# A change to a kernel

A Trainium2 kernel in raw Bass. Each change is traced through the code before it is run; then its result is given, and at the end why.

## The inputs

From the reference program:

~~~python
D_MODEL = 1024
BATCH = 1
SEQ = 2048
DEPTH = 2
DEC_BATCH = 8
DEC_SEQ = 1
PAST_LEN = 8192
PAGE_SIZE = 128
MIX_WIDTH = D_MODEL
A_HEADS = 8
A_HEAD_DIM = MIX_WIDTH // 2 // A_HEADS
A_WIDTH = A_HEADS * A_HEAD_DIM
Q_BLOCK = 128
B_GROUPS = 8
B_WIDTH = MIX_WIDTH - A_WIDTH
B_GROUP_DIM = B_WIDTH // B_GROUPS
B_CHUNK = 128
C_HEADS = 4
C_WIDTH = MIX_WIDTH
C_HEAD_DIM = C_WIDTH // C_HEADS
C_CHUNK = 128
CONV_W = 4
N_ATTN_LAYERS = (DEPTH + 1) // 2
N_MLSTM_LAYERS = DEPTH // 2
EVEN_COLS = 4 * A_WIDTH + A_HEADS + 3 * B_WIDTH
ODD_COLS = 3 * C_WIDTH + 2 * C_HEADS
EPS = 1e-6
kernel_name = "fox_gmlp_mlstm_hybrid_step"
F32 = jnp.float32
~~~

The reference program's inputs, by name, type and shape:

~~~text
x_prompt: float32 [1, 2048, 1024]
x_sample: float32 [8, 1, 1024]
cache_k: float32 [1, 640, 128, 8, 64]
cache_v: float32 [1, 640, 128, 8, 64]
cache_logf: float32 [1, 640, 128, 8]
state_c: float32 [1, 8, 4, 256, 256]
state_n: float32 [1, 8, 4, 256]
state_m: float32 [1, 8, 4]
state_conv: float32 [1, 8, 3, 1024]
page_table: int32 [8, 64]
norm_g: float32 [2, 1024]
final_g: float32 [1024]
even_w_in: float32 [1, 1024, 3592]
even_b_f: float32 [1, 8]
gmlp_ln_g: float32 [1, 512]
gmlp_ln_b: float32 [1, 512]
gmlp_w_s: float32 [1, 8, 128, 128]
gmlp_b_s: float32 [1, 8, 128]
even_w_out: float32 [1, 1024, 1024]
odd_w_in: float32 [1, 1024, 3080]
odd_b_i: float32 [1, 4]
odd_b_f: float32 [1, 4]
conv_w: float32 [1, 4, 1024]
conv_b: float32 [1, 1024]
mlstm_w_q: float32 [1, 4, 256, 256]
mlstm_w_k: float32 [1, 4, 256, 256]
mlstm_w_v: float32 [1, 4, 256, 256]
mlstm_norm_g: float32 [1, 1024]
mlstm_skip: float32 [1, 1024]
odd_w_out: float32 [1, 1024, 1024]
~~~

## The kernel

This version passes the check below. Parts that the changes do not touch are left out, as marked.

~~~python
import concourse.bass as bass
from concourse import mybir
from contextlib import ExitStack
F32 = mybir.dt.float32
BF16 = mybir.dt.bfloat16
I32 = mybir.dt.int32
ALU = mybir.AluOpType
ACT = mybir.ActivationFunctionType
AX = mybir.AxisListType
P = 128
D = 1024
KC = D // P
SEQ = 2048
NT = SEQ // P
NB = 8
PAGES = 64
N_PHYS = 640
AH, AD = 8, 64
AW = AH * AD
BW = 512
BG = 8
CH, CD = 4, 256
CW = CH * CD
EVEN_COLS = 4 * AW + AH + 3 * BW
ODD_COLS = 3 * CW + 2 * CH
# ... lines 26 to 29 left out
LEAD = 2
def wait_stage(eng, stage, tile, back=0, per_tile=1, nth=None):
    nth = per_tile if nth is None else nth
    eng.wait_ge(stage, (tile + (LEAD - back)) * per_tile + nth)
def wait_dma(eng, stage, tile, back=0, dmas=1):
    eng.wait_ge(stage, (tile + (LEAD + 1 - back)) * (16 * dmas))
class Chain:
    def __init__(self, sem, names):
        self.sem, self.names = sem, names
# ... lines 39 to 42 left out
class Scope:
    def __init__(self, nc, stack, tag):
        self.nc, self.stack, self.tag, self.taken = nc, stack, tag, []
        stack.callback(self.close)
    def close(self):
        if self.taken:
# ... lines 49 to 56 stand in the diff
        self.taken.append(self.nc.alloc_semaphore(name=f"{self.tag}_{name}"))
        return self.taken[-1]
    def sems(self, names):
        return {n: self.sem(n) for n in names.split()}
def even_project(nc, io, keep):
    with ExitStack() as stack:
# ... lines 63 to 65 left out
        xT = [s.sb(f"xT{i}", [P, KC, P]) for i in range(2)]
        g_row = s.sb("g_row", [P, D])
# ... lines 68 to 77 left out
        ssq = s.sb("ssq", [P, 1])
# ... lines 79 to 88 left out
        PJ = [s.ps(f"PJ{i}") for i in range(4)]
        MX = s.ps("MX")
        SM = s.ps("SM")
        BANK = {"vb": PJ[0], "u": PJ[1], "zb": PJ[2], "za": PJ[3], "q": PJ[0], "k": PJ[1], "v": PJ[2]}
        SBANK = {"vb": PJ[0], "u": PJ[1], "zb": PJ[2], "za": PJ[3], "q": TR[0], "k": TR[1], "v": MX}
        w_s_in = xT[1]
        SROW = {"vb": 0, "u": 32, "zb": 64, "za": 96, "q": 0, "k": 32, "v": 64}
        zb_raw = xT[1][0:NB, 0:4, :].rearrange("p k n -> p (k n)")
        za_raw = xT[1][0:NB, 4:8, :].rearrange("p k n -> p (k n)")
        with ExitStack() as st2:
            s2 = Scope(nc, st2, "ep0")
            loads = s2.sems("x vec ws pages")
            w_in = [s2.sem(f"w{k}") for k in range(KC)]
            const = s2.sem("const")
# ... lines 103 to 106 left out
            xs = x_in[0][0:NB, :]
# ... lines 108 to 117 left out
                sp.wait_ge(step.sem, step.names.index("gates") + 1)
# ... lines 119 to 160 left out
            def _(act):
# ... lines 162 to 179 left out
                part = lambda name: SBANK[name][SROW[name]:SROW[name] + NB, :]
# ... lines 181 to 190 left out
            def _(dve):
# ... lines 192 to 210 left out
                wide = lambda ap: ap[:].unsqueeze(2).to_broadcast([NB, BG, 64])
# ... lines 212 to 244 left out
        with ExitStack() as st2:
            s2 = Scope(nc, st2, "ep1")
            ld = s2.sems("x0 x1 qb0 qb1 kp0 kp1 kp2 kp3")
# ... lines 248 to 351 left out
            def _(dve):
# ... lines 353 to 366 left out
                def body(t, pair, r, last):
# ... lines 368 to 374 left out
                    def total(g):
# ... lines 376 to 378 left out
                        first = r * 32 + 2 * g
                        dst = keep["scores"][:, bass.ds(pair, 1), :, first:first + 2].rearrange("p a h g -> p (a g) h")
# ... lines 381 to 430 left out
            def _(pe):
# ... lines 432 to 440 left out
                def body(t, pair, r, last):
                    def project(name, bank_users):
                        for stage, back in bank_users:
                            wait_stage(pe, st[stage], t, back=back)
                        for k in range(KC):
                            op = nc.tensor.matmul(BANK[name][:], xT[r][:, k, :], w[:, k, COL[name]:COL[name] + 512], start=k == 0, stop=k == KC - 1)
                        op.then_inc(st[f"p_{name}"], 1)
# ... lines 448 to 467 left out
def decode_softmax(nc, io, keep):
    HG = AH * PAGES
    with ExitStack() as st:
# ... lines 471 to 476 left out
        pz, sz = s.sb("pz", [P, NT * AH]), s.sb("sz", [NB, AH])
# ... lines 478 to 486 left out
        B = [s.ps(f"B{i}") for i in range(8)]
# ... lines 488 to 499 left out
        heads = lambda ap: ap.rearrange("p (n g) -> p n g", g=PAGES)
# ... lines 501 to 523 left out
        def _(act):
# ... lines 525 to 532 left out
            def copy_out(i):
                act.wait_ge(turned, i + 1)
                for h in range(2):
                    dst = lf[:, 2 * i:2 * i + 2, 256 * h:256 * h + 256].rearrange("p b (h g) -> p h b g", h=4)
# ... lines 537 to 616 left out
                    nc.tensor.matmul(B[b][:], keep["after"][:], lf[:, b, :], start=True, stop=False)
# ... lines 618 to 635 left out
def attend(nc, io, keep):
    with ExitStack() as st:
        s = Scope(nc, st, "at")
        w_out, w_in = keep["w_out"], keep["w_out_in"]
        HP = AH // 2
        GR = SEQ // 512
# ... lines 642 to 650 stand in the diff
        stage = [s.sb(f"stage{i}", [P, AW]) for i in range(4)]
        xh = [s.sb(f"xh{i}", [P, 512]) for i in range(2)]
        vpage = [s.sb(f"vpage{i}", [P, 2, AW]) for i in range(RING)]
        acc = s.sb("acc", [P, 2, AW])
        rc = s.sb("rc", [P, 512])
        mT = [s.sb(f"mT{i}", [P, 512], BF16) for i in range(2)]
        cT = s.sb("cT", [P, SEQ], BF16)
# ... lines 658 to 669 left out
        O, Z, Y, T = (s.ps(n) for n in "OZYT")
        const, c_const = s.sem("const"), s.sem("c_const")
# ... lines 672 to 680 left out
        k_scored, exped, used = s.sem("k_scored"), s.sem("exped"), s.sem("used")
        turned, evac = s.sem("turned"), s.sem("evac")
        o_free, z_free, inverted, gated = s.sem("o_free"), s.sem("z_free"), s.sem("inverted"), s.sem("gated")
        projected, h_ready = s.sem("projected"), s.sem("h_ready")
# ... lines 685 to 695 stand in the diff
            qi, b = divmod(n - first[u], u // HP + 1)
            return u, qi, b, 512 if b < u // HP else (qi + 1) * P
        def slot2(i):
            u = unit_of[i]
            j = i - first[u]
            lo = P * max(0, j - 4 * (u // HP))
# ... lines 702 to 789 left out
        loads = [e for e, (kind, _, _) in enumerate(turns) if kind in "kqx"]
# ... lines 791 to 798 left out
        early = sum(e < t_end[0] for e in loads)
        first_in = [s.sem(f"first_in{n}") for n in range(early)]
        def stage_in(eng, n):
            kind, t, half = turns[loads[n]]
            landed = first_in[n] if n < early else staged[n % 4]
            if n >= 4:
                eng.wait_ge(turned, loads[n - 4] + 1)
# ... lines 806 to 816 left out
        def _(sp):
# ... lines 818 to 821 left out
            for k in fetch:
# ... lines 823 to 826 left out
                        sp.wait_ge(turned, d_turn[before // 32] + 1)
# ... lines 828 to 833 stand in the diff
            nc.gpsimd.memset(pc[:], 0.0).then_inc(c_const, 1)
# ... lines 835 to 839 left out
            for hh in range(2):
                rows = slice(64 * hh, 64 * hh + 64)
                for half in range(2):
                    nc.gpsimd.affine_select(out=m_qk[rows, half, :], in_=m_qk[rows, half, :], compare_op=ALU.is_ge, fill=NEG,
                                            base=-64 * half, pattern=[[1, P]], channel_multiplier=-1).then_inc(const, 1)
                    nc.gpsimd.affine_select(out=m_kq[rows, half, :], in_=m_kq[rows, half, :], compare_op=ALU.is_ge, fill=NEG,
                                            base=64 * half, pattern=[[-1, P]], channel_multiplier=1).then_inc(const, 1)
# ... lines 847 to 884 left out
        def _(act):
            def evacuate(e):
                kind, a, half = turns[e]
                T = t_bank(e)
# ... lines 889 to 897 left out
                else:
# ... lines 899 to 901 left out
                    if kind == "k":
                        dst = KT[:, :, a * P:(a + 1) * P]
                    else:
                        dst = yB[:, :, at] if half else yA[(a // 4) % 2][:, :, at]
                    nc.scalar.activation(dst, T[:].rearrange("p (k n) -> p k n", k=4), ACT.Copy).then_inc(evac, 1)
            def exp(i):
                u, j, lo, n = slot2(i)
# ... lines 909 to 914 left out
            def invert(u):
                act.wait_ge(used, 2 * first[u + 1])
# ... lines 917 to 921 left out
            def scale_page(k, j):
                act.wait_ge(vp_in[slot_of[k]], 32 * (use_no[k] + 1))
                for h in range(AH):
                    part = vpage[slot_of[k]][:, j, h * AD:(h + 1) * AD]
# ... lines 926 to 930 left out
            for i in range(STEPS):
                if i > 1 and i - 1 == first[unit_of[i - 1]]:
# ... lines 933 to 935 left out
                    evacuate(e)
# ... lines 937 to 942 stand in the diff
                for k, j in scale_at[i]:
                    scale_page(k, j)
            for e in range(t_end[STEPS + TAIL], TE):
# ... lines 946 to 1042 left out
        def _(pe):
            halves = (slice(0, 64), slice(64, 128))
            def turn(e):
                kind, a, half = turns[e]
                T = t_bank(e)
# ... lines 1048 to 1097 left out
            def score_keys(i):
                u, j, lo, n = slot2(i)
# ... lines 1100 to 1115 left out
            def product(i):
                u, j, lo, n = slot2(i)
# ... lines 1118 to 1131 left out
            def project(y):
                t, m = y // 2, y % 2
                g = t // 4
                if y == 0:
                    pe.wait_ge(w_in, 16 * KC)
                if y % 8 == 0:
                    pe.wait_ge(gated, HP * (g + 1))
                    pe.wait_ge(evac, x_turn[4 * g + 3, 1] + 1)
                    if g == GR - 1:
                        pe.wait_ge(exped, 2 * STEPS)
                        pe.wait_ge(maxed, STEPS)
                need = y if y <= 8 * (GR - 1) else max(8 * (GR - 1) + 1, y - 3)
                if need:
                    pe.wait_ge(h_ready, need)
                for k in range(KC):
                    op = nc.tensor.matmul(y_bank(y), (yA[g % 2] if k < HP else yB)[:, k % HP, (t % 4) * P:(t % 4 + 1) * P], w_out[:, k, 512 * m:512 * m + 512], start=k == 0, stop=k == KC - 1)
                op.then_inc(projected, 1)
# ... lines 1149 to 1182 left out
        with ExitStack() as st2:
# ... lines 1184 to 1189 left out
            rows, xs, vs, own = yA[0][0:NB, 0:2, :].rearrange("p a n -> p (a n)"), yA[1][0:NB, 0:2, :].rearrange("p a n -> p (a n)"), stage[0][0:NB, :], stage[1][0:NB, :]
# ... lines 1191 to 1209 left out
            def _(dve):
# ... lines 1211 to 1226 left out
                nc.vector.tensor_tensor(v3(own), v3(own), total.unsqueeze(2).to_broadcast([NB, AH, AD]), ALU.mult).then_inc(step.sem, 1)
                step.wait(dve, "gate")
                nc.vector.scalar_tensor_tensor(rows[:, 0:AW], own, 0.5, rows[:, 0:AW], ALU.mult, ALU.mult).then_inc(step.sem, 1)
                step.wait(dve, "residual")
                nc.vector.tensor_tensor(xs[:, 0:512], xs[:, 0:512], S1[0:NB, 0, :], ALU.add)
                nc.vector.tensor_tensor(xs[:, 512:D], xs[:, 512:D], moved, ALU.add).then_inc(step.sem, 1)
            @block.tensor
            def _(pe):
# ... lines 1235 to 1243 left out
                step.wait(pe, "project")
# ... lines 1245 to 1248 left out
                op.then_inc(step.sem, 1)
# ... lines 1250 to 1269 stand in the diff
            th = s2.sb("th", [P, KC, P])
            G = wq
            uT = s2.sb("uT", [P, KC, P])
            kw = s2.sb("kw", [P, CW])
            va = s2.sb("va", [P, CH, A1])
            state = s2.sb("state", [P, CH, 2, A1])
            sz, tho = s2.sb("sz", [P, D]), s2.sb("tho", [P, D])
# ... lines 1277 to 1279 left out
            skx = s2.sb("skx", [P, D])
            ssq, msq, rstd = (s2.sb(n, [P, 1]) for n in ("ssq", "msq", "rstd"))
# ... lines 1282 to 1288 left out
            M = s2.sb("M", [CH, P])
# ... lines 1290 to 1296 stand in the diff
            y_stored = s2.sem("y_stored")
            last_out = s2.sem("last_out")
            q = s2.sems("ssq msq rstd xn "
                        "p_xT p_xc p_z p_g p_o p_cum p_u p_v p_skip p_gT p_M p_S p_inter p_intra p_c "
                        "a_xT a_xc a_th a_cv0 a_z a_abs a_e a_ln a_o a_u a_kw a_v a_w a_dd a_inter "
                        "d_cv0 d_cv1 d_cv2 d_cv carried d_sz d_g8 d_lf d_bb d_gg d_M d_ml d_dd d_wlh d_m d_skip d_sm d_num "
                        "d_den d_den2 d_dinv d_hc d_st d_mv d_var d_hn d_A d_B d_E d_y d_c rs4")
# ... lines 1304 to 1311 stand in the diff
                with eng.Fori(1, NT - 1) as t:
                    body(t)
                body(NT - 1, last=True)
            def begin(eng, names):
                for n in names.split():
# ... lines 1317 to 1333 stand in the diff
                        sp.dma_start(x[:], io["h1"][bass.ds((t + 1) * P, P), :]).then_inc(ld["x"], 16)
                    else:
                        with nc.allow_non_contiguous_dma(reason="small outputs"):
                            wait_stage(sp, q["a_xc"], t)
                            for c in range(KC):
                                sp.dma_start(io["conv_prompt"][:, c * P:(c + 1) * P].rearrange("j p -> p j"), xcT[:, c, P:P + 3]).then_inc(last_out, 16)
# ... lines 1340 to 1342 left out
                            sp.dma_start(io["n_prompt"].rearrange("o (h c p) -> p (o h) c", p=P, c=2), state[:, :, :, CD]).then_inc(last_out, 16)
                        sp.dma_start(io["c_prompt"].rearrange("(h c p) v -> p (h c) v", p=P, c=2), state[:, :, :, 0:CD].rearrange("p h c v -> p (h c) v")).then_inc(last_out, 16)
                    wait_stage(sp, q["d_y"], t)
                    sp.dma_start(io["y2"][bass.ds(t * P, P), :], sz[:]).then_inc(y_stored, 16)
# ... lines 1347 to 1350 left out
            def _(pool):
                begin(pool, "rstd rs4")
                nc.gpsimd.memset(xcT[:, :, 0:3], 0.0).then_inc(const, 1)
                nc.gpsimd.memset(state[:], 0.0).then_inc(const, 1)
                nc.gpsimd.memset(va[:, :, CD:A1], 1.0).then_inc(const, 1)
# ... lines 1356 to 1358 left out
                nc.gpsimd.memset(sel[:], 0.0).then_inc(const, 1)
# ... lines 1360 to 1373 stand in the diff
                    wait_stage(pool, q["d_var"], t)
                    wait_stage(pool, q["d_hn"], t, back=1)
                    nc.gpsimd.tensor_tensor(rs4[:], var4[:], keep["minus_half"][:].to_broadcast([P, CH]), ALU.pow).then_inc(q["rs4"], 1)
# ... lines 1377 to 1391 stand in the diff
                    wait_stage(act, q["msq"], t, back=1)
                    nc.scalar.activation(skx[:], x[:], ACT.Square, accum_out=ssq[:]).then_inc(q["ssq"], 1)
                def turn_out(t):
                    wait_stage(act, q["p_xT"], t)
                    wait_stage(act, q["p_o"], t, back=1)
# ... lines 1397 to 1415 stand in the diff
                    wait_stage(act, q["d_lf"], t, back=1)
# ... lines 1417 to 1428 left out
                    op.then_inc(q["a_xc"], 1)
                    wait_stage(act, q["a_xc"], t)
                    wait_stage(act, q["p_S"], t, back=1)
                    for c in range(KC):
                        op = nc.scalar.activation(cv[:, c, :], xcT[:, c, 3:P + 3], ACT.Identity, bias=cb[:, c:c + 1], scale=cw[:, c, 3:4])
# ... lines 1434 to 1439 stand in the diff
                    wait_dma(act, y_stored, t, back=1)
                    for m in range(2):
                        op = nc.scalar.activation(sz[:, 512 * m:512 * m + 512], B[6 + m][:], ACT.Tanh, scale=0.5)
                    op.then_inc(q["a_z"], 1)
                    wait_stage(act, q["p_o"], t)
# ... lines 1445 to 1479 left out
                for n in range(8):
                    act.wait_ge(c_made, 8)
                    nc.scalar.activation(state[:, n // 2, n % 2, :], B[n][:, 0:A1], ACT.Copy).then_inc(c_ready, 1)
            @block.vector
# ... lines 1484 to 1491 stand in the diff
                    nc.vector.tensor_scalar(msq[:], ssq[:], 1.0 / D, EPS, ALU.mult, ALU.add).then_inc(q["msq"], 1)
                def normed(t):
                    wait_stage(dve, q["rstd"], t)
# ... lines 1495 to 1500 stand in the diff
                        op.then_inc(q[stage], 1)
                        wait_stage(dve, q[stage], t)
                    wait_stage(dve, q["p_g"], t)
                    small("d_g8", nc.vector.tensor_tensor(g8[:], B[2][:, 0:8], b_if[:], ALU.add))
# ... lines 1505 to 1583 left out
                    small("d_B", nc.vector.tensor_tensor(inter[:, :, 0:CD], inter[:, :, 0:CD], ngh[:].rearrange("p (h v) -> p h v", h=CH), ALU.mult))
                    small("d_E", nc.vector.tensor_tensor(inter[:, :, 0:CD], inter[:, :, 0:CD], skx[:].rearrange("p (h v) -> p h v", h=CH), ALU.add))
                    sz4 = sz[:].rearrange("p (h v) -> p h v", h=CH)
                    small("d_y", nc.vector.scalar_tensor_tensor(sz4, inter[:, :, 0:CD], 0.5, sz4, ALU.mult, ALU.mult))
                tiles(dve, body)
# ... lines 1589 to 1651 stand in the diff
                    op.then_inc(q["p_v"], 1)
# ... lines 1653 to 1690 left out
                    for n in range(8):
# ... lines 1692 to 1696 left out
                        nc.tensor.matmul(B[UPD[n]][:, 0:A1], kw[:, h * CD + c * P:h * CD + (c + 1) * P], va[:, h, :], start=True, stop=True).then_inc(q["p_c"], 1)
                tiles(pe, body)
                wait_stage(pe, q["d_c"], NT - 1, per_tile=8)
                for n in range(8):
                    h, e = n // 2, n % 2
                    for c in range(2):
                        op = nc.tensor.matmul(B[n][:, 0:A1], wk[:, h, c, e * P:(e + 1) * P], state[:, h, c, :], start=c == 0, stop=c == 1)
# ... lines 1704 to 1710 stand in the diff
            qTm = s2.sb("qTm", [P, KC, NB, NB])
            eye = s2.sb("eye", [P, NB, NB])
            fresh = [s2.sb(f"fresh{i}", [P, 2 * CD]) for i in range(3)]
            ad = s2.sb("ad", [NB, NB, CH])
            a_bc = s2.sb("a_bc", [P, NB * CH])
            wkT = s2.sb("wkT", [P, KC * NB])
            ssq, msq, rstd = (s2.sb(n, [P, 1]) for n in ("ssq", "msq", "rstd"))
            g8 = s2.sb("g8", [NB, 8])
            e4, lf, m4, pr, mt, qk, qn, smw, den, dinv, var4, rs4 = (s2.sb(n, [NB, CH]) for n in (
                "e4", "lf", "m4", "pr", "mt", "qk", "qn", "smw", "den", "dinv", "var4", "rs4"))
# ... lines 1721 to 1728 stand in the diff
            v_bc = [buf[:, i, :] for i in range(2)]
            n = xs
            kw, tmp, th = tap[:, 1, :], tap[:, 2, :], tap[:, 3, :]
            STRIP = (32, 64, 0, 0, 96, 32)
            BANK = (B[1], B[2], B[3], B[6], B[4], B[5])
            QKV = (0, 32, 64)
            T, O = (B[4], B[5]), (B[6], B[7])
            xload, load, nload, stored, eyed, wq_in = (s2.sem(i) for i in ("xload", "load", "nload", "stored", "eyed", "wq_in"))
            tap_made, tap_added = s2.sem("tap_made"), s2.sem("tap_added")
            c_in = [s2.sem(f"c_in{i}") for i in range(SLOTS)]
            c_out = [s2.sem(f"c_out{i}") for i in range(SLOTS)]
            conv_put, v_put, v_in = s2.sem("conv_put"), s2.sem("v_put"), [s2.sem(f"v_in{i}") for i in range(2)]
            read, crossed, updated = (s2.sem(i) for i in ("read", "crossed", "updated"))
            w_f = [s2.sem(f"w_f{k}") for k in range(KC)]
# ... lines 1743 to 1749 left out
            gate = Chain(s2.sem("gate"), "sz g8 abs exp ln lf prior mt dd edd".split())
            done = lambda name: step.names.index(name) + 1
            h4 = lambda ap: ap.rearrange("p (h v) -> p h v", h=CH)
            wide = lambda ap: ap.unsqueeze(2).to_broadcast([NB, CH, CD])
# ... lines 1754 to 1761 left out
            def _(sp):
                sp.dma_start(xs[:], io["h1_sample"]).then_inc(xload, 16)
                sp.dma_start(wq[:], io["w_q"].rearrange("h (c p) e -> p h c e", p=P)).then_inc(wq_in, 16)
                sp.dma_start(buf[0:NB, :, :], io["state_conv"]).then_inc(load, 16)
                for j in range(4):
                    sp.dma_start(tap[:, j, :], io["conv_w"][j, :].partition_broadcast(NB)).then_inc(load, 16)
                sp.dma_start(acc[:], io["conv_b"].partition_broadcast(NB)).then_inc(load, 16)
                sp.dma_start(m4[:], io["state_m"]).then_inc(load, 16)
                sp.wait_ge(step.sem, done("turn"))
# ... lines 1771 to 1777 stand in the diff
                        sp.wait_ge(turned, t - 1)
                    sp.dma_start(y[t % 2], io["y2"][t * P:(t + 1) * P, :]).then_inc(y_in[t % 2], 16)
                def residual(t):
                    if t >= 2:
                        sp.wait_ge(squared, t - 1)
                    if t < NT:
                        sp.dma_start(hr[t % 2], io["h1"][t * P:(t + 1) * P, :]).then_inc(h_in[t % 2], 16)
# ... lines 1785 to 1788 left out
                sp.dma_start(C[0], state[0]).then_inc(c_in[0], 16)
                sp.dma_start(g_final, io["final_g"].partition_broadcast(P)).then_inc(g_in, 16)
                gated(1)
                residual(1)
                sp.wait_ge(step.sem, done("gates"))
                sp.wait_ge(load, 16 * 7)
                sp.dma_start(io["conv_sample"][:, 0:2, :], buf[0:NB, 1:3, :]).then_inc(conv_put, 16)
                sp.dma_start(io["conv_sample"][:, 2, :], xc[:]).then_inc(conv_put, 16)
                sp.dma_start(C[1], state[1]).then_inc(c_in[1], 16)
# ... lines 1798 to 1832 left out
            def _(act):
# ... lines 1834 to 1838 left out
                part = lambda j: BANK[j][STRIP[j]:STRIP[j] + NB, :]
# ... lines 1840 to 1894 left out
                        act.wait_ge(step.sem, done("wkT"))
# ... lines 1896 to 1927 left out
            def _(dve):
# ... lines 1929 to 1974 left out
                    do("wk", lambda: V.tensor_tensor(h4(kw), h4(ks[:]), wide(dd[:, 0:4]), ALU.mult))
# ... lines 1976 to 1983 left out
                    do("wkT", lambda: V.tensor_copy(wkT[:], B[0][:, KC * NB:2 * KC * NB]))
# ... lines 1985 to 2016 left out
                    do("B", lambda: V.tensor_tensor(qs[:], qs[:], ngh[0:NB, :], ALU.mult))
# ... lines 2018 to 2020 left out
                def tile(t):
# ... lines 2022 to 2036 left out
                    V.tensor_scalar(msq[0:c, :], ssq[0:c, :], 1.0 / D, EPS, ALU.mult, ALU.add).then_inc(averaged, 1)
# ... lines 2038 to 2052 left out
            def _(pe):
                ident8 = keep["ident"][0:NB, 0:NB]
                step.wait(pe, "turn")
                for k in range(KC):
                    op = nc.tensor.transpose(B[0][:, k * NB:(k + 1) * NB], xs[:, k * P:(k + 1) * P], ident8)
                op.then_inc(step.sem, 1)
                step.wait(pe, "proj1")
# ... lines 2060 to 2071 stand in the diff
                        pe.wait_ge(yT_ready, t)
                    if t < NT:
# ... lines 2074 to 2081 left out
                def project(t):
                    pe.wait_ge(yT_ready, t + 1)
                    if t == NT:
# ... lines 2085 to 2091 stand in the diff
                    for m in range(2):
                        if t:
                            pe.wait_ge(summed, 2 * t - 1 + m)
# ... lines 2095 to 2101 stand in the diff
                    if b == 0:
# ... lines 2103 to 2108 left out
                    if b == NB - 1:
                        pe.wait_ge(step.sem, done("a_bc"))
                        pe.wait_ge(read, NB)
                        pe.sem_inc(step.sem, 1)
# ... lines 2113 to 2143 left out
def build(nc, ins, outs):
    def scratch(name, shape):
        return nc.dram_tensor(f"scratch_{name}", shape, F32, kind="Internal").ap()
    io = {
        "x_prompt": ins["x_prompt"].rearrange("a s d -> (a s) d"),
        "x_sample": ins["x_sample"].rearrange("b a d -> (b a) d"),
        "cache_k": ins["cache_k"].rearrange("l n p h d -> (l n p) (h d)"),
        "cache_v": ins["cache_v"].rearrange("l n p h d -> (l n p) (h d)"),
        "cache_logf": ins["cache_logf"].rearrange("l n p h -> (l n) (p h)"),
# ... lines 2153 to 2187 left out
    with ExitStack() as stack:
        g = Scope(nc, stack, "g")
        keep = {
# ... lines 2191 to 2194 left out
            "half": g.sb("half", [P, 1]),
            "fg": g.sb("fg", [P, NT, AH]), "negc": g.sb("negc", [P, NT, AH]),
# ... lines 2197 to 2202 stand in the diff
            layer0_out = Scope(nc, layer0, "g1")
            keep["w_out"], keep["w_out_in"] = layer0_out.sb("w_out", [P, KC, D]), layer0_out.sem("w_out_in")
            decode_softmax(nc, io, keep)
            attend(nc, io, keep)
        mlstm(nc, io, keep)
_INS = ['x_prompt', 'x_sample', 'cache_k', 'cache_v', 'cache_logf', 'state_c', 'state_n', 'state_m', 'state_conv', 'page_table',
        'norm_g', 'final_g', 'even_w_in', 'even_b_f', 'gmlp_ln_g', 'gmlp_ln_b', 'gmlp_w_s', 'gmlp_b_s', 'even_w_out',
        'odd_w_in', 'odd_b_i', 'odd_b_f', 'conv_w', 'conv_b', 'mlstm_w_q', 'mlstm_w_k', 'mlstm_w_v', 'mlstm_norm_g',
        'mlstm_skip', 'odd_w_out']
# ... lines 2212 to 2228 left out
    for name, shape in _OUTS:
# ... lines 2230 to 2233 left out
~~~

## The check

Each version is built for the chip and then run in the instruction-level simulator with its race detector on. The run must end, and the outputs must be finite and agree with the reference within bounds. A version can fail by a data race, a semaphore race, a deadlock, NaN or inf, wrong values, a read of memory that it has not written, or a refusal by the build. The simulator fills memory that was never written with NaN and refuses most reads of bytes that still belong to an earlier tile.

## Change 1, to the kernel above

~~~diff
--- before.py
+++ after.py
@@ -49,8 +49,8 @@
             self.nc.all_engine_barrier()
             self.nc.clear_and_free_semaphores(self.taken)
             self.nc.all_engine_barrier()
-    def sb(self, name, shape, dt=F32):
-        return self.stack.enter_context(self.nc.sbuf_tensor(f"{self.tag}_{name}", shape, dt))
+    def sb(self, name, shape, dt=F32, side="left"):
+        return self.stack.enter_context(self.nc.sbuf_tensor(f"{self.tag}_{name}", shape, dt, side=side))
     def ps(self, name, shape=(P, 512), dt=F32):
         return self.stack.enter_context(self.nc.psum_tensor(f"{self.tag}_{name}", list(shape), dt))
     def sem(self, name):
@@ -642,9 +642,9 @@
         UN = GR * HP
         RING = 5
         OWN = 2
-        KT = s.sb("KT", [P, HP, SEQ])
-        QT = [s.sb(f"QT{i}", [P, 512]) for i in range(3)]
-        V = s.sb("V", [P, NT, AW])
+        KT = s.sb("KT", [P, HP, SEQ], side="right")
+        V = s.sb("V", [P, NT, AW], side="right")
+        QT = [s.sb(f"QT{i}", [P, 512], side="right") for i in range(3)]
         yA = [s.sb(f"yA{i}", [P, HP, 512]) for i in range(2)]
         yB = s.sb("yB", [P, KC - HP, 512])
         PT = [s.sb(f"PT{i}", [P, 2, 512]) for i in range(3)]
@@ -685,11 +685,13 @@
         weighed, scaled, added = s.sem("weighed"), s.sem("scaled"), s.sem("added")
         def count(u):
             return 4 * (u // HP + 1)
+        soon = keep["early"]
         first = [0]
         for u in range(UN):
             first.append(first[-1] + count(u))
         STEPS = first[UN]
         TAIL = 8
+        USED_ALL = 2 * STEPS
         unit_of = [u for u in range(UN) for _ in range(count(u))]
         def slot1(n):
             u = unit_of[n]
@@ -828,6 +830,18 @@
                 for j in range(2):
                     page = sp.value_load(pages[k // 32:k // 32 + 1, 2 * (k % 32) + j:2 * (k % 32) + j + 1], min_val=0, max_val=N_PHYS - 1)
                     sp.dma_start(vpage[slot_of[k]][:, j, :], io["cache_v"][bass.ds(page * P, P), :]).then_inc(vp_in[slot_of[k]], 16)
+            sp.wait_ge(used, USED_ALL)
+            sp.dma_start(QT[1][:], io["h1"][0:P, 0:512]).then_inc(soon["x"], 16)
+            sp.dma_start(QT[0][:], io["h1"][0:P, 512:D]).then_inc(soon["x"], 16)
+            sp.dma_start(KT[:, 3, 0:D], io["norm_g"][1, :].partition_broadcast(P)).then_inc(soon["g_row"], 16)
+            with nc.allow_non_contiguous_dma(reason="gates are eight wide, convolution weights by channel"):
+                sp.dma_start(QT[2][:, 400:464].rearrange("p (k c) -> p k c", k=KC), io["odd_w_in"][:, 3 * CW:3 * CW + 8].rearrange("(k p) c -> p k c", p=P)).then_inc(soon["gates"], 16)
+                sp.dma_start(QT[2][:, 464:468], io["odd_b_i"].partition_broadcast(P)).then_inc(soon["small"], 16)
+                sp.dma_start(QT[2][:, 468:472], io["odd_b_f"].partition_broadcast(P)).then_inc(soon["small"], 16)
+                sp.dma_start(QT[2][:, 472:480], io["conv_b"].rearrange("(c p) -> p c", p=P)).then_inc(soon["small"], 16)
+                for j in range(4):
+                    sp.dma_start(QT[2][:, 480:512].rearrange("p (k j) -> p k j", k=KC)[:, :, j], io["conv_w"][j, :].rearrange("(c p) -> p c", p=P)).then_inc(soon["small"], 16)
+            sp.dma_start(KT[:, 3, D:2 * D], io["norm_c"].partition_broadcast(P)).then_inc(soon["small"], 16)
         @block.gpsimd
         def _(pool):
             nc.gpsimd.memset(cpc, 0.0).then_inc(c_const, 1)
@@ -937,6 +951,10 @@
                 for k, j in scale_at[i]:
                     scale_page(k, j)
             invert(UN - 1)
+            for n, name in enumerate(("w_q", "w_k", "w_v")):
+                act.dma_start(KT[:, n, :].rearrange("p (h c e) -> p h c e", h=CH, c=2), io[name].rearrange("h (c p) e -> p h c e", p=P)).then_inc(soon["heads"], 16)
+            for k in range(KC):
+                act.dma_start(V[:, 2 * k:2 * k + 2, :].rearrange("p t c -> p (t c)"), io["odd_w_in"][k * P:(k + 1) * P, 0:CW]).then_inc(soon["first"], 16)
             for i in range(STEPS, STEPS + TAIL):
                 for e in range(t_end[i], t_end[i + 1]):
                     evacuate(e)
@@ -1250,20 +1268,24 @@
 def mlstm(nc, io, keep):
     with ExitStack() as st:
         s = Scope(nc, st, "ml")
-        w = s.sb("w", [P, KC, ODD_COLS])
-        wq, wk, wv = (s.sb(n, [P, CH, 2, CD]) for n in ("wq", "wk", "wv"))
-        g_row, ngh, skiph = (s.sb(n, [P, D]) for n in ("g_row", "ngh", "skiph"))
-        cw = s.sb("cw", [P, KC, 4])
-        cb = s.sb("cb", [P, KC])
-        b_if = s.sb("b_if", [P, 2 * CH])
+        ngh, g_row = (s.sb(n, [P, D], side="right") for n in ("ngh", "g_row"))
+        wv, wk, wq = (s.sb(n, [P, CH, 2, CD], side="right") for n in ("wv", "wk", "wq"))
+        w_xc = s.sb("w_xc", [P, KC, CW], side="right")
+        x = s.sb("x", [P, D], side="right")
+        cw = s.sb("cw", [P, KC, 4], side="right")
+        cb = s.sb("cb", [P, KC], side="right")
+        b_if = s.sb("b_if", [P, 2 * CH], side="right")
+        w_if = s.sb("w_if", [P, KC, 2 * CH], side="right")
+        skiph = s.sb("skiph", [P, D], side="right")
+        w_zo = s.sb("w_zo", [P, KC, 2 * CW], side="right")
+        soon = keep["early"]
         bank_stack = st.enter_context(ExitStack())
         bank_scope = Scope(nc, bank_stack, "mb")
         B = [bank_scope.ps(f"B{i}") for i in range(8)]
-        GATES = 3 * CW
         A1 = CD + 1
         with ExitStack() as st2:
             s2 = Scope(nc, st2, "mp")
-            x = s2.sb("x", [P, D])
+            s2.taken += list(soon.values())
             xT = s2.sb("xT", [P, KC, P])
             xcT = s2.sb("xcT", [P, KC, P + 3])
             cv = s2.sb("cv", [P, KC, P])
@@ -1290,7 +1312,7 @@
             low = s2.sb("low", [CH, P])
             sel = s2.sb("sel", [CH, CH, P])
             loads, const = s2.sem("loads"), s2.sem("const")
-            w_gate, w_first, w_z, w_o, w_qk, w_v = (s2.sem(n) for n in ("w_gate", "w_first", "w_z", "w_o", "w_qk", "w_v"))
+            w_z, w_o = (s2.sem(n) for n in ("w_z", "w_o"))
             wT_turned, wT_copied, g_made, g_ready = (s2.sem(n) for n in ("wT_turned", "wT_copied", "g_made", "g_ready"))
             c_made, c_ready = s2.sem("c_made"), s2.sem("c_ready")
             ld = s2.sems("x")
@@ -1304,8 +1326,9 @@
             INTER, INTRA = (7, 3, 0, 1), (6, 2, 4, 5)
             UPD = INTER + INTRA
             half = lambda t_: t_.rearrange("p (h e d) -> p h e d", h=2, e=2)
-            wqT = [half(kw[:]), half(skx[:])]
+            wqT = [half(kw[:]), half(uT[:].rearrange("p k n -> p (k n)"))]
             wkT = [half(th[:].rearrange("p k n -> p (k n)")), half(tho[:])]
+            GB = (3, 4, 5, 0)
             block = st2.enter_context(nc.Block())
             def tiles(eng, body):
                 body(0, first=True)
@@ -1317,17 +1340,11 @@
                     eng.sem_inc(q[n], LEAD * {"p_inter": 4, "p_intra": 4, "p_c": 8, "a_inter": 4, "d_num": 4, "d_c": 8}.get(n, 1))
             @block.sync
             def _(sp):
-                sp.sem_inc(ld["x"], 16 * LEAD)
+                sp.sem_inc(ld["x"], 16 * (LEAD + 1))
                 sp.sem_inc(y_stored, 16 * LEAD)
-                sp.dma_start(x[:], io["h1"][0:P, :]).then_inc(ld["x"], 16)
-                for n, dst in (("w_q", wq), ("w_k", wk)):
-                    sp.dma_start(dst[:], io[n].rearrange("h (c p) e -> p h c e", p=P)).then_inc(w_qk, 16)
-                with nc.allow_non_contiguous_dma(reason="gates are eight wide"):
-                    sp.dma_start(w[:, :, GATES:GATES + 8], io["odd_w_in"][:, GATES:GATES + 8].rearrange("(k p) c -> p k c", p=P)).then_inc(w_gate, 16)
-                for sem, lo, hi in ((w_first, 0, CW), (w_z, CW, 2 * CW), (w_o, 2 * CW, 3 * CW)):
+                for sem, lo in ((w_z, 0), (w_o, CW)):
                     for k in range(KC):
-                        sp.dma_start(w[:, k, lo:hi], io["odd_w_in"][k * P:(k + 1) * P, lo:hi]).then_inc(sem, 16)
-                sp.dma_start(wv[:], io["w_v"].rearrange("h (c p) e -> p h c e", p=P)).then_inc(w_v, 16)
+                        sp.dma_start(w_zo[:, k, lo:lo + CW], io["odd_w_in"][k * P:(k + 1) * P, CW + lo:2 * CW + lo]).then_inc(sem, 16)
                 def body(t, first=False, last=False):
                     if not last:
                         wait_stage(sp, q["p_xT"], t)
@@ -1360,14 +1377,15 @@
                 pool.wait_ge(const, 7)
                 nc.gpsimd.affine_select(out=sel[:], in_=sel[:], compare_op=ALU.not_equal, fill=1.0, base=0,
                                         pattern=[[-1, CH], [0, P]], channel_multiplier=1).then_inc(const, 1)
-                pool.wait_ge(loads, 16 * 10)
-                nc.gpsimd.tensor_tensor(ngh[:], ngh[:], keep["half"][:].to_broadcast([P, D]), ALU.mult).then_inc(const, 1)
-                nc.gpsimd.tensor_tensor(skiph[:], skiph[:], keep["half"][:].to_broadcast([P, D]), ALU.mult).then_inc(const, 1)
                 def norm(t):
                     wait_stage(pool, q["xn"], t, back=1)
                     wait_stage(pool, q["msq"], t)
                     nc.gpsimd.tensor_tensor(rstd[:], msq[:], keep["minus_half"][:], ALU.pow).then_inc(q["rstd"], 1)
                 norm(0)
+                pool.wait_ge(loads, 16)
+                pool.wait_ge(soon["small"], 16 * 8)
+                nc.gpsimd.tensor_tensor(ngh[:], ngh[:], keep["half"][:].to_broadcast([P, D]), ALU.mult).then_inc(const, 1)
+                nc.gpsimd.tensor_tensor(skiph[:], skiph[:], keep["half"][:].to_broadcast([P, D]), ALU.mult).then_inc(const, 1)
                 def body(t, first=False, last=False):
                     if not last:
                         norm(t + 1)
@@ -1377,15 +1395,7 @@
                 tiles(pool, body)
             @block.scalar
             def _(act):
-                act.dma_start(g_row[:], io["norm_g"][1, :].partition_broadcast(P)).then_inc(loads, 16)
-                act.dma_start(ngh[:], io["norm_c"].partition_broadcast(P)).then_inc(loads, 16)
                 act.dma_start(skiph[:], io["skip"].partition_broadcast(P)).then_inc(loads, 16)
-                act.dma_start(b_if[:, 0:CH], io["odd_b_i"].partition_broadcast(P)).then_inc(loads, 16)
-                act.dma_start(b_if[:, CH:2 * CH], io["odd_b_f"].partition_broadcast(P)).then_inc(loads, 16)
-                with nc.allow_non_contiguous_dma(reason="convolution weights by channel"):
-                    act.dma_start(cb[:], io["conv_b"].rearrange("(c p) -> p c", p=P)).then_inc(loads, 16)
-                    for j in range(4):
-                        act.dma_start(cw[:, :, j], io["conv_w"][j, :].rearrange("(c p) -> p c", p=P)).then_inc(loads, 16)
                 begin(act, "ssq a_xT a_xc a_th a_cv0 a_z a_abs a_e a_ln a_o a_u a_kw a_v a_w a_dd a_inter")
                 def square(t):
                     wait_dma(act, ld["x"], t)
@@ -1397,19 +1407,15 @@
                     for m in range(2):
                         op = nc.scalar.activation(xT[:, 4 * m:4 * m + 4, :], B[4 + m][:].rearrange("p (k n) -> p k n", k=4), ACT.Copy)
                     op.then_inc(q["a_xT"], 1)
+                act.wait_ge(soon["x"], 32)
                 square(0)
-                wait_stage(act, q["ssq"], 0)
-                act.wait_ge(wT_turned, 2)
                 for j, dst in enumerate((wqT, wkT)):
+                    act.wait_ge(wT_turned, j + 1)
                     for h in range(CH):
                         op = nc.scalar.activation(dst[h // 2][:, h % 2, :, :], B[4 * j + h][:].rearrange("p (e d) -> p e d", e=2), ACT.Copy)
-                op.then_inc(wT_copied, 1)
-                act.wait_ge(g_made, 1)
-                for h in range(CH):
-                    op = nc.scalar.activation(G[:, h, :, :], B[h][:].rearrange("p (c d) -> p c d", c=2), ACT.Copy)
-                op.then_inc(g_ready, 1)
+                    op.then_inc(wT_copied, 1)
                 turn_out(0)
-                act.wait_ge(loads, 16 * 10)
+                act.wait_ge(soon["small"], 16 * 8)
                 def body(t, first=False, last=False):
                     k4 = lambda ap: ap.rearrange("p (k n) -> p k n", k=4)
                     wait_stage(act, q["d_g8"], t)
@@ -1434,6 +1440,11 @@
                     op.then_inc(q["a_cv0"], 1)
                     if not last:
                         square(t + 1)
+                    if first:
+                        act.wait_ge(g_made, 1)
+                        for h in range(CH):
+                            op = nc.scalar.activation(G[:, h, :, :], B[GB[h]][:].rearrange("p (c d) -> p c d", c=2), ACT.Copy)
+                        op.then_inc(g_ready, 1)
                     wait_stage(act, q["d_cv2"], t)
                     nc.scalar.activation(th[:], cv[:], ACT.Tanh, scale=0.5).then_inc(q["a_th"], 1)
                     wait_stage(act, q["p_z"], t)
@@ -1484,8 +1495,7 @@
             def _(dve):
                 begin(dve, "msq xn d_cv0 d_cv1 d_cv2 d_cv carried d_sz d_g8 d_lf d_bb d_gg d_M d_ml d_dd d_wlh d_m d_skip d_sm d_num "
                            "d_den d_den2 d_dinv d_hc d_st d_mv d_var d_hn d_A d_B d_E d_y d_c")
-                dve.wait_ge(loads, 16 * 10)
-                dve.wait_ge(const, 10)
+                dve.wait_ge(soon["g_row"], 16)
                 def mean_square(t):
                     wait_stage(dve, q["ssq"], t)
                     wait_stage(dve, q["rstd"], t, back=1)
@@ -1495,6 +1505,8 @@
                     nc.vector.scalar_tensor_tensor(x[:], x[:], rstd[:], g_row[:], ALU.mult, ALU.mult).then_inc(q["xn"], 1)
                 mean_square(0)
                 normed(0)
+                dve.wait_ge(soon["small"], 16 * 8)
+                dve.wait_ge(const, 10)
                 def body(t, first=False, last=False):
                     flat = lambda ap: ap.rearrange("p k n -> p (k n)")
                     def small(stage, op):
@@ -1589,63 +1601,66 @@
             @block.tensor
             def _(pe):
                 begin(pe, "p_xT p_xc p_z p_g p_o p_cum p_u p_v p_skip p_gT p_M p_S p_inter p_intra p_c")
-                pe.wait_ge(w_qk, 32)
+                pe.wait_ge(soon["heads"], 48)
                 for j, src in enumerate((wq, wk)):
                     for h in range(CH):
                         for e in range(2):
                             for c in range(2):
                                 op = nc.tensor.transpose(B[4 * j + h][:, (2 * e + c) * P:(2 * e + c + 1) * P], src[:, h, c, e * P:(e + 1) * P], keep["ident"][:])
                     op.then_inc(wT_turned, 1)
-                pe.wait_ge(wT_copied, 1)
-                for h in range(CH):
-                    for c in range(2):
-                        for e in range(2):
-                            op = nc.tensor.matmul(B[h][:, c * CD:(c + 1) * CD], wqT[h // 2][:, h % 2, e, c * P:(c + 1) * P], wkT[h // 2][:, h % 2, e, :],
-                                                  start=e == 0, stop=e == 1)
-                op.then_inc(g_made, 1)
+                def product_of_weights():
+                    pe.wait_ge(wT_copied, 2)
+                    for h in range(CH):
+                        if h == 3:
+                            wait_stage(pe, q["a_xc"], 0)
+                        for c in range(2):
+                            for e in range(2):
+                                op = nc.tensor.matmul(B[GB[h]][:, c * CD:(c + 1) * CD], wqT[h // 2][:, h % 2, e, c * P:(c + 1) * P], wkT[h // 2][:, h % 2, e, :],
+                                                      start=e == 0, stop=e == 1)
+                    op.then_inc(g_made, 1)
                 def turn(t):
                     wait_stage(pe, q["xn"], t)
                     wait_stage(pe, q["a_v"], t, back=1)
                     for k in range(KC):
                         op = nc.tensor.transpose(B[4 + k // 4][:, (k % 4) * P:(k % 4 + 1) * P], x[:, k * P:(k + 1) * P], keep["ident"][:])
                     op.then_inc(q["p_xT"], 1)
+                pe.wait_ge(wT_copied, 2)
                 turn(0)
-                pe.wait_ge(g_ready, 1)
                 pe.wait_ge(const, 10)
                 def body(t, first=False, last=False):
                     def project(banks, col, stage):
                         for m in range(2):
                             for k in range(KC):
-                                op = nc.tensor.matmul(B[banks[m]][:], xT[:, k, :], w[:, k, col + 512 * m:col + 512 * m + 512], start=k == 0, stop=k == KC - 1)
+                                op = nc.tensor.matmul(B[banks[m]][:], xT[:, k, :], w_zo[:, k, col + 512 * m:col + 512 * m + 512], start=k == 0, stop=k == KC - 1)
                         op.then_inc(q[stage], 1)
                     wait_stage(pe, q["a_xT"], t)
                     wait_stage(pe, q["d_c"], t, back=1, per_tile=8)
                     if first:
-                        pe.wait_ge(w_gate, 16)
+                        pe.wait_ge(soon["gates"], 16)
                     for k in range(KC):
-                        op = nc.tensor.matmul(B[2][:, 0:8], xT[:, k, :], w[:, k, GATES:GATES + 8], start=k == 0, stop=k == KC - 1)
+                        op = nc.tensor.matmul(B[2][:, 0:8], xT[:, k, :], w_if[:, k, :], start=k == 0, stop=k == KC - 1)
                     op.then_inc(q["p_g"], 1)
                     if first:
-                        pe.wait_ge(w_first, 16 * KC)
+                        pe.wait_ge(soon["first"], 16 * KC)
                     for c in range(KC):
                         for k in range(KC):
-                            op = nc.tensor.matmul(B[c // 4][:, (c % 4) * P:(c % 4 + 1) * P], w[:, k, c * P:(c + 1) * P], xT[:, k, :], start=k == 0, stop=k == KC - 1)
+                            op = nc.tensor.matmul(B[c // 4][:, (c % 4) * P:(c % 4 + 1) * P], w_xc[:, k, c * P:(c + 1) * P], xT[:, k, :], start=k == 0, stop=k == KC - 1)
                     op.then_inc(q["p_xc"], 1)
                     if first:
+                        product_of_weights()
                         pe.wait_ge(w_z, 16 * KC)
-                    project((6, 7), CW, "p_z")
+                    project((6, 7), 0, "p_z")
                     wait_stage(pe, q["d_lf"], t)
                     nc.tensor.matmul(B[2][:, 8:12], keep["upto"][:], lf[:], start=True, stop=True)
                     nc.tensor.matmul(B[2][:, 12:16], keep["ones"][:], lf[:], start=True, stop=True)
                     nc.tensor.matmul(B[2][0:CH, 16:17], lf[:], keep["ones"][:, 0:1], start=True, stop=True).then_inc(q["p_cum"], 1)
                     wait_stage(pe, q["a_xc"], t)
                     if first:
+                        pe.wait_ge(g_ready, 1)
                         pe.wait_ge(w_o, 16 * KC)
-                    project((0, 1), 2 * CW, "p_o")
+                    project((0, 1), CW, "p_o")
                     wait_stage(pe, q["d_gg"], t)
                     nc.tensor.transpose(B[2][0:CH, 32:32 + P], gg[:], keep["ident"][:]).then_inc(q["p_gT"], 1)
-                    if first:
-                        pe.wait_ge(w_v, 16)
                     for h in range(CH):
                         for c in range(2):
                             op = nc.tensor.matmul(B[4 + h // 2][:, (h % 2) * CD:(h % 2 + 1) * CD], xcT[:, 2 * h + c, 3:P + 3], wv[:, h, c, :], start=c == 0, stop=c == 1)
@@ -1704,7 +1719,8 @@
                     op.then_inc(c_made, 1)
         with ExitStack() as st2:
             s2 = Scope(nc, st2, "md")
-            xs, xc, sz, tho, acc, qs, ks, vs = (s2.sb(n, [NB, D]) for n in ("xs", "xc", "sz", "tho", "acc", "qs", "ks", "vs"))
+            xs = x[0:NB, :]
+            xc, sz, tho, acc, qs, ks, vs = (s2.sb(n, [NB, D]) for n in ("xc", "sz", "tho", "acc", "qs", "ks", "vs"))
             buf = s2.sb("buf", [P, 3, D])
             tap = s2.sb("tap", [NB, 4, D])
             xT, cT, xcT = (s2.sb(n, [P, KC, NB]) for n in ("xT", "cT", "xcT"))
@@ -1721,8 +1737,8 @@
             dd = s2.sb("dd", [NB, 12])
             st6, mv = s2.sb("st6", [NB, CH, 6]), s2.sb("mv", [NB, CH, 2])
             SLOTS = 3
-            C = [w[:, i, D:3 * D].rearrange("p (h c v) -> p h c v", h=CH, c=2) for i in range(SLOTS)]
-            spot = lambda i: w[:, 3 + i // 2, D + (i % 2) * D:2 * D + (i % 2) * D]
+            C = [w_zo[:, i, :].rearrange("p (h c v) -> p h c v", h=CH, c=2) for i in range(SLOTS)]
+            spot = lambda i: w_zo[:, 3 + i // 2, (i % 2) * D:D + (i % 2) * D]
             y, hr, o = ([spot(2 * j + i) for i in range(2)] for j in range(3))
             yT = [spot(6 + i).rearrange("p (k n) -> p k n", k=KC) for i in range(2)]
             g_final = spot(8)
@@ -1771,7 +1787,7 @@
                 sp.dma_start(n[:], io["state_n"]).then_inc(nload, 16)
                 sp.wait_ge(step.sem, done("proj1"))
                 for k in range(KC):
-                    sp.dma_start(w[:, k, 0:D], io["odd_w_out"][k * P:(k + 1) * P, :]).then_inc(w_f[k], 16)
+                    sp.dma_start(w_xc[:, k, :], io["odd_w_out"][k * P:(k + 1) * P, :]).then_inc(w_f[k], 16)
                 sp.wait_ge(step.sem, done("project"))
                 def gated(t):
                     if t >= 2:
@@ -2060,12 +2076,12 @@
                 for group in ((2, 0, 1, 4), (3, 5)):
                     for k in range(KC):
                         for j in group:
-                            op = nc.tensor.matmul(BANK[j][STRIP[j]:STRIP[j] + NB, :], xT[:, k, :], w[:, k, 512 * j:512 * j + 512],
-                                                  start=k == 0, stop=k == KC - 1)
+                            part = w_xc[:, k, 512 * j:512 * j + 512] if j < 2 else w_zo[:, k, 512 * j - CW:512 * j - CW + 512]
+                            op = nc.tensor.matmul(BANK[j][STRIP[j]:STRIP[j] + NB, :], xT[:, k, :], part, start=k == 0, stop=k == KC - 1)
                     if len(group) == 4:
                         op.then_inc(step.sem, 1)
                 for k in range(KC):
-                    op = nc.tensor.matmul(B[7][0:NB, 0:8], xT[:, k, :], w[:, k, GATES:GATES + 8], start=k == 0, stop=k == KC - 1)
+                    op = nc.tensor.matmul(B[7][0:NB, 0:8], xT[:, k, :], w_if[:, k, :], start=k == 0, stop=k == KC - 1)
                 op.then_inc(step.sem, 1)
                 def turn(t):
                     if t:
@@ -2085,7 +2101,7 @@
                         pe.wait_ge(summed, 2 * t)
                         for k in range(KC):
                             for m in range(2):
-                                op = nc.tensor.matmul(O[m][32 * m:32 * m + NB, :], yT[t % 2][:, k, 0:NB], w[:, k, 512 * m:512 * m + 512],
+                                op = nc.tensor.matmul(O[m][32 * m:32 * m + NB, :], yT[t % 2][:, k, 0:NB], w_xc[:, k, 512 * m:512 * m + 512],
                                                       start=k == 0, stop=k == KC - 1)
                         op.then_inc(projected, 2)
                         return
@@ -2095,7 +2111,7 @@
                         for k in range(KC):
                             if t == 0 and m == 0:
                                 pe.wait_ge(w_f[k], 16)
-                            op = nc.tensor.matmul(O[m][:], yT[t % 2][:, k, :], w[:, k, 512 * m:512 * m + 512], start=k == 0, stop=k == KC - 1)
+                            op = nc.tensor.matmul(O[m][:], yT[t % 2][:, k, :], w_xc[:, k, 512 * m:512 * m + 512], start=k == 0, stop=k == KC - 1)
                         op.then_inc(projected, 1)
                 def token(b):
                     pe.wait_ge(c_in[b % SLOTS], 16 * (b // SLOTS + 1))
@@ -2197,6 +2213,7 @@
             "s_dec": g.sb("s_dec", [P, 4 * NB]), "s_fg": g.sb("s_fg", [NB, AH]), "s_self": g.sb("s_self", [NB, AH]),
             "idx": g.sb("idx", [P, 4], I32), "w_sum": g.sb("w_sum", [P, NB * AH]),
         }
+        keep["early"] = {n: nc.alloc_semaphore(name=f"early_{n}") for n in ("x", "g_row", "gates", "small", "heads", "first")}
         with ExitStack() as layer0:
             keep["scores"] = Scope(nc, layer0, "g0").sb("scores", [P, NB, AH, PAGES])
             even_project(nc, io, keep)
~~~

### Trace

1. The diff in order.
 - `Scope.sb` gains `side`.
 - Attend: `KT`, `V`, `QT` move to the right side in that order, and `soon` and `USED_ALL = 2 * STEPS` are added.
 - Attend, sync queue: twelve DMAs after `sp.wait_ge(used, USED_ALL)`.
 - Attend, scalar queue: three head weights into `KT`, eight slices into `V`, after `invert(UN - 1)`.
 - mlstm: `w` splits into `w_xc`, `w_if`, `w_zo`; the constants and `x` go to the right; early semaphores join `s2.taken`; `wqT[1]` uses `uT`; `GB = (3, 4, 5, 0)`; sync, pool, scalar, vector and tensor prologues change; the weight product moves into tile 0.
 - Decode scope: `xs = x[0:NB, :]`, and `C`, `spot` and matmul operands are re-indexed.
 - Build: six early semaphores.

2. Do the early bytes sit where mlstm reads them? Take the right side as growing down from top T. Attend: `KT` is 32 KiB, [T-32K, T); `V` 32 KiB, [T-64K, T-32K); `QT0` [T-66K, T-64K); `QT1` [T-68K, T-66K); `QT2` [T-70K, T-68K). mlstm: `ngh` [T-4K, T), `g_row` [T-8K, T-4K), `wv` to T-16K, `wk` to T-24K, `wq` to T-32K, `w_xc` [T-64K, T-32K), `x` [T-68K, T-64K). `KT[:, 0]` is then `wq`, row 1 `wk`, row 2 `wv`; `KT[:, 3, 0:D]` is `g_row` and the upper half `ngh`. `V[:, 2k:2k+2]` is 4 KiB, which is `w_xc[:, k, :]`. `x` has its low half in `QT1`, and `QT1` receives columns 0:512. All agree.

3. The small ones: below T-68K come `cw` (32 floats, `QT2` 480:512), `cb` (472:480), `b_if` (464:472), `w_if` (64 floats, 400:464). The DMAs name exactly these ranges, with biases at 464:468 and 468:472. `skiph` lies below and is loaded inside mlstm. The bytes are all written; they are read under a later tensor's name at the same address.

4. Space: old `w` is 8·3080·4 = 98560 bytes; new 32768 + 65536 + 256 = 98560. `x` leaves the prompt scope and replaces `xs` in the decode scope, 4096 each. No growth.

5. Is the old data dead when the early DMAs write? `invert(UN - 1)` already waits `used` at `2 * first[UN]`, equal to `USED_ALL`, so that count is reachable. It follows the last product on the tensor queue, and matmuls complete in program order by the Trainium skill's TensorE page, so earlier score matmuls on `KT` and `QT` are finished too. The scalar engine has passed the same wait. Whether an unprinted tail line still touches these buffers cannot be seen; the printed tail uses `yA`, `yB`, `stage` and `w_out`.

6. Is `h1[0:P]` stored before the early read? The read waits only on `used`. `project(y)` for y up to 24 waits `h_ready >= y`, and the last group alone waits for `exped` at `2 * STEPS`, which suggests the earlier groups run among the steps. With two `xh` buffers, producing a later half should require the store of the half two before it to be complete; tile 0 is halves 0 and 1. The tensor engine would then pass `h_ready` before its last `used`, ordering the store through that chain. The store and its wait are left out, so this remains the least visible dependency.

7. Early semaphore totals: `x` 2 DMAs, 32; `g_row` 16; `gates` 16; `small` 2 + 1 + 4 + 1 = 8, 128; `heads` 48; `first` 128. The waits use exactly these full values. Each is waited inside the prompt scope before its closing barrier and clear; attend's close clears only its own `taken`.

8. `ld["x"]`: `wait_dma(act, ld["x"], 0)` needs 3·16 = 48, supplied by `sem_inc(16 * (LEAD + 1))`. Tile 1 needs 64, the first real load. The data of tile 0 is covered by `act.wait_ge(soon["x"], 32)`, and vector's reach of `x` goes through `ssq`, `msq`, `rstd`.

9. Prologue cycle? Vector waits only `g_row`, then `ssq` from `square(0)`; pool's `norm(0)` needs `msq`, then makes `ngh` and `skiph`, bringing `const` from 8 to 10. Scalar after `square(0)` copies on `wT_turned` 1 and 2, then waits `p_xT`. Tensor waits `wT_copied` 2, then `xn`, then after `turn(0)` `const` 10. Each need points backwards, so there is no cycle. `loads` now has one DMA and pool waits 16; the three printed waits at 160 are gone.

10. Does dropping the `ssq` wait on scalar matter? It protected `skx` when that held `wqT[1]`. Now `uT` holds it, and `square(1)` writing `skx` no longer touches weights.

11. Weight product, tile 0: banks 3, 4, 5 were drained by `wT_copied` 2, and 4 and 5 also by `a_xT`, waited at body start. Bank 0 holds `p_xc`; `if h == 3: wait_stage(pe, q["a_xc"], 0)` covers it. Scalar reaches `g_made` after `a_xc`, `cv` and `square(1)`; the last needs the load issued after `p_xT` and `msq` of tile 0. No loop back to `p_z`.

12. Lifetimes of `kw`, `uT`, `th`, `tho`: scalar writes `th` after its `g_made` wait, and the other scalar stages follow it in the body. `G` overwrites `wq` after the transposes and the product. Tensor waits `g_ready` before `project((0, 1), ...)` rewrites bank 0, and before later use of banks 3 to 5. In between it writes banks 6, 7 and 2, while scalar reads 3, 4, 5, 0, so no bank meets two engines.

13. The `wv` wait is subsumed by `heads` 48 on the tensor engine. `cw`, `cb`, `b_if` are guarded by `small` on scalar and vector, and `w_if` by `gates`.

14. Decode: `C[i]` is 2048 floats of `w_zo[:, i]`, three slots; `spot(8)` reaches index 7. Projection j = 2..5 uses `512 * j - CW` = 0..1536. `w_xc` is reloaded after `proj1`, whose group (2, 0, 1, 4) includes both `w_xc` readers. `w_zo` is reused after `project`.

15. No fault found. The riskiest new access is the early `io["h1"][0:P]` read, closed on the printed lines by `used` behind `h_ready`, with the store itself unseen; next is the cross-scope addressing, closed by the sums in steps 2 and 3. The forecast is a pass.

Verdict before the run: it passes the check (chance of passing: 78 in 100).

### Result

The version read memory that it had not written, or went out of bounds.

~~~text
RuntimeError: Attempt to read data for sbuf tensor ml_x (id: 118) accessed memory that's potentially conflicting with
  - at_QT0 (line 53, 
~~~

## Trying a fix

The message refuses a read of `ml_x`, id 118, because its bytes still belong to `at_QT0`, allocated at line 53, the return of `Scope.sb`; it is cut there. The early DMAs write columns 512:D of `h1` through `QT[0]` and 0:512 through `QT[1]`. Then `attend` closes, `mlstm` allocates `x` over those bytes with `side="right"`, and `square(0)` reads it with no write under its own name. Equal addresses pass on no ownership. The same slip covers `g_row`, `ngh`, the head weights, `w_xc` and the small constants. A repair has to keep one tensor alive from DMA to read. Allocating `KT`, `V` and one three-row `QT` in scope `g` just before `attend` does that, and both functions view them.

~~~diff
--- before.py
+++ after.py
@@ -643,7 +643,6 @@
         RING = 5
         OWN = 2
-        KT = s.sb("KT", [P, HP, SEQ], side="right")
-        V = s.sb("V", [P, NT, AW], side="right")
-        QT = [s.sb(f"QT{i}", [P, 512], side="right") for i in range(3)]
+        KT, V, q_rows = keep["right"]
+        QT = [q_rows[:, i, :] for i in range(3)]
         yA = [s.sb(f"yA{i}", [P, HP, 512]) for i in range(2)]
         yB = s.sb("yB", [P, KC - HP, 512])
@@ -832,6 +831,6 @@
                     sp.dma_start(vpage[slot_of[k]][:, j, :], io["cache_v"][bass.ds(page * P, P), :]).then_inc(vp_in[slot_of[k]], 16)
             sp.wait_ge(used, USED_ALL)
-            sp.dma_start(QT[1][:], io["h1"][0:P, 0:512]).then_inc(soon["x"], 16)
-            sp.dma_start(QT[0][:], io["h1"][0:P, 512:D]).then_inc(soon["x"], 16)
+            sp.dma_start(QT[0][:], io["h1"][0:P, 0:512]).then_inc(soon["x"], 16)
+            sp.dma_start(QT[1][:], io["h1"][0:P, 512:D]).then_inc(soon["x"], 16)
             sp.dma_start(KT[:, 3, 0:D], io["norm_g"][1, :].partition_broadcast(P)).then_inc(soon["g_row"], 16)
             with nc.allow_non_contiguous_dma(reason="gates are eight wide, convolution weights by channel"):
@@ -1269,12 +1268,14 @@
     with ExitStack() as st:
         s = Scope(nc, st, "ml")
-        ngh, g_row = (s.sb(n, [P, D], side="right") for n in ("ngh", "g_row"))
-        wv, wk, wq = (s.sb(n, [P, CH, 2, CD], side="right") for n in ("wv", "wk", "wq"))
-        w_xc = s.sb("w_xc", [P, KC, CW], side="right")
-        x = s.sb("x", [P, D], side="right")
-        cw = s.sb("cw", [P, KC, 4], side="right")
-        cb = s.sb("cb", [P, KC], side="right")
-        b_if = s.sb("b_if", [P, 2 * CH], side="right")
-        w_if = s.sb("w_if", [P, KC, 2 * CH], side="right")
+        k_rows, v_rows, q_rows = keep["right"]
+        g_row, ngh = k_rows[:, 3, 0:D], k_rows[:, 3, D:2 * D]
+        wq, wk, wv = (k_rows[:, i, :].rearrange("p (h c e) -> p h c e", h=CH, c=2) for i in range(3))
+        w_xc = v_rows[:].rearrange("p t c -> p (t c)").rearrange("p (k d) -> p k d", k=KC)
+        x = q_rows[:, 0:2, :].rearrange("p a n -> p (a n)")
+        cw = q_rows[:, 2, 480:512].rearrange("p (k j) -> p k j", k=KC)
+        cb = q_rows[:, 2, 472:480]
+        b_if = q_rows[:, 2, 464:472]
+        w_if = q_rows[:, 2, 400:464].rearrange("p (k c) -> p k c", k=KC)
+        gap = q_rows[:, 2, 0:400]
         skiph = s.sb("skiph", [P, D], side="right")
         w_zo = s.sb("w_zo", [P, KC, 2 * CW], side="right")
@@ -1309,6 +1310,6 @@
             mv = s2.sb("mv", [P, CH, 2])
             mrow, blrow = s2.sb("mrow", [CH, 1]), s2.sb("blrow", [CH, 1])
-            M = s2.sb("M", [CH, P])
-            low = s2.sb("low", [CH, P])
+            M = gap[0:CH, 0:P]
+            low = gap[0:CH, P:2 * P]
             sel = s2.sb("sel", [CH, CH, P])
             loads, const = s2.sem("loads"), s2.sem("const")
@@ -1724,11 +1725,11 @@
             buf = s2.sb("buf", [P, 3, D])
             tap = s2.sb("tap", [NB, 4, D])
-            xT, cT, xcT = (s2.sb(n, [P, KC, NB]) for n in ("xT", "cT", "xcT"))
+            xT, cT, xcT = (gap[:, 64 * i:64 * i + 64].rearrange("p (k n) -> p k n", k=KC) for i in range(3))
             qTm = s2.sb("qTm", [P, KC, NB, NB])
-            eye = s2.sb("eye", [P, NB, NB])
+            eye = gap[:, 192:256].rearrange("p (a b) -> p a b", a=NB)
             fresh = [s2.sb(f"fresh{i}", [P, 2 * CD]) for i in range(3)]
-            ad = s2.sb("ad", [NB, NB, CH])
-            a_bc = s2.sb("a_bc", [P, NB * CH])
-            wkT = s2.sb("wkT", [P, KC * NB])
+            ad = gap[0:NB, 352:384].rearrange("p (b h) -> p b h", b=NB)
+            a_bc = gap[:, 320:352]
+            wkT = gap[:, 256:320]
             ssq, msq, rstd = (s2.sb(n, [P, 1]) for n in ("ssq", "msq", "rstd"))
             g8 = s2.sb("g8", [NB, 8])
@@ -2221,4 +2222,6 @@
             keep["w_out"], keep["w_out_in"] = layer0_out.sb("w_out", [P, KC, D]), layer0_out.sem("w_out_in")
             decode_softmax(nc, io, keep)
+            keep["right"] = (g.sb("KT", [P, AH // 2, SEQ], side="right"), g.sb("V", [P, NT, AW], side="right"),
+                             g.sb("QT", [P, 3, 512], side="right"))
             attend(nc, io, keep)
         mlstm(nc, io, keep)
~~~

Every early byte is now written and read through one live tensor. Attend keeps its total. The 1600 unused bytes of the third `QT` row would grow `mlstm`; 1024 are reused in the prompt and 1536 in decode, leaving small growth. Remaining risks are that space, the left allocations being freed while older right ones live on, and views where tensors stood on left-out lines. A pass is somewhat likelier than not. Chance of passing: 66 in 100.

The patched version passed the check.

The run confirms that storage kept alive from DMA to read satisfies the check, and that the new space fits in the simulated build; the patched version was not run on a chip. The patch removes the ownership fault, adds no wait and keeps every early load. Apart from where some buffers sit, it issues the same loads and reads as change 1. It makes the lifetime explicit so that the check accepts it, and no printed result shows a fault that a chip would have met. It gives up 576 bytes in the prompt scope and 64 in decode. No run tested the `gap` hunks alone, so their need is not proven.

## Why change 1 failed

The rule comes from the check: most reads of bytes that still belong to an earlier tile are refused. `soon["x"]` orders the data in time and does not change the owner. Before the change, `sp.dma_start(x[:], io["h1"][0:P, :])` stood inside mlstm, so tile 0 was written under the tensor that `square(0)` reads.

On a chip an SBUF operand is only a start address with steps and counts, by the Trainium skill's SBUF page. If the right side packs downward, as the reported overlap fits, the reads of change 1 address the bytes that its early loads wrote, and then only the checker objects. This is inferred from the code and was not run on a chip.

The trace in hindsight. Step 3 went wrong, and step 2 led into it. It wrote "they are read under a later tensor's name at the same address" and treated equal addresses as sufficient. The statement of the check rules out exactly that case; step 3 had it in hand and did not test it.

The sign was in the diff: the sync queue's own load of tile 0 was deleted from mlstm, and no mlstm line before `square(0)` took its place as a write of `x`.

Step 15 repeated the error by closing the cross-scope addressing "by the sums". The counts recheck: 98560 bytes, `small` at 128, `ld["x"]` at 48. Step 6's doubt about the `h1` store was not the fault; the patched version keeps that early read behind the same `used` wait.

To carry over. When a load is moved ahead of the scope that reads it, check that it writes the same live tensor the reader names; matching addresses of a freed and a new tensor do not satisfy a checker that tracks owners.
